# A change to a kernel

A Trainium2 kernel in raw Bass. Each change is traced through the code before it is run; then its result is given, and at the end why.

## The inputs

From the reference program:

~~~python
D_MODEL = 1024
BATCH = 1
SEQ = 1024
DEPTH = 1
DEC_BATCH = 8
DEC_SEQ = 1
PAST_LEN = 1024
PAGE_SIZE = 128
HEAD_DIM = 64
A_HEADS = 8
A_KV_HEADS = 4
A_GROUP = A_HEADS // A_KV_HEADS
D_ATTN = A_HEADS * HEAD_DIM
IDX_HEADS = 8
IDX_DIM = 64
TOPK_MAX = 256
Q_BLOCK = 128
N_BUCKETS = 32
MAX_DISTANCE = 128
H_HEADS = 8
H_KEY = 64
H_VAL = 64
D_HKEY = H_HEADS * H_KEY
D_HGRN = H_HEADS * H_VAL
HG_CHUNK = 64
D_MIX = D_ATTN + D_HGRN
EPS = 1e-6
SPLIT_WIDTHS = (D_ATTN, A_KV_HEADS * HEAD_DIM, A_KV_HEADS * HEAD_DIM, D_ATTN,
                IDX_HEADS * IDX_DIM, IDX_HEADS, IDX_DIM,
                D_HKEY, D_HKEY, D_HGRN, D_HGRN)
D_IN = sum(SPLIT_WIDTHS)
kernel_name = 'hymba_dsa_hgrn2_step'
F32 = jnp.float32
_drawn_inputs = setup_inputs
def setup_inputs(seed: int = 0) -> dict:
    key = jax.random.key(seed)
    ks = jax.random.split(key, 16)
    n_pages = PAST_LEN // PAGE_SIZE
    n_pool = (DEC_BATCH * n_pages * 5) // 4
    nrm = jax.random.normal
    page_table = jax.random.permutation(ks[0], n_pool)[:DEC_BATCH * n_pages]
    page_table = page_table.reshape(DEC_BATCH, n_pages).astype(jnp.int32)
    return {
        'x_prompt': nrm(ks[1], (BATCH, SEQ, D_MODEL), F32),
        'x_sample': nrm(ks[2], (DEC_BATCH, DEC_SEQ, D_MODEL), F32),
        'cache_k': nrm(ks[3], (DEPTH, n_pool, PAGE_SIZE, A_KV_HEADS, HEAD_DIM), F32),
        'cache_v': nrm(ks[4], (DEPTH, n_pool, PAGE_SIZE, A_KV_HEADS, HEAD_DIM), F32),
        'cache_ik': nrm(ks[5], (DEPTH, n_pool, PAGE_SIZE, IDX_DIM), F32),
        'state_hgrn': 0.5 * nrm(ks[6], (DEPTH, DEC_BATCH, H_HEADS, H_KEY, H_VAL), F32),
        'page_table': page_table,
        'rel_bias': 0.5 * nrm(ks[7], (N_BUCKETS, A_HEADS), F32),
        'ln_g': 1.0 + 0.1 * nrm(ks[8], (DEPTH, D_MODEL), F32),
        'w_in': nrm(ks[9], (DEPTH, D_MODEL, D_IN), F32) * D_MODEL ** -0.5,
        'q_norm_g': 1.0 + 0.1 * nrm(ks[10], (DEPTH, HEAD_DIM), F32),
        'k_norm_g': 1.0 + 0.1 * nrm(ks[11], (DEPTH, HEAD_DIM), F32),
        'hgrn_lb': nrm(ks[12], (DEPTH + 1, D_HKEY), F32),
        'hgrn_norm_g': 1.0 + 0.1 * nrm(ks[13], (DEPTH, H_VAL), F32),
        'w_out': nrm(ks[14], (DEPTH, D_MIX, D_MODEL), F32) * D_MIX ** -0.5,
    }
def setup_inputs(seed=0):
    import zlib
    import numpy as np
    out = dict(_drawn_inputs(seed))
    spreads = {}
    factors = {'rel_bias': 3.125, 'q_norm_g': 8.0}
    for name, (base, spread) in spreads.items():
        noise = np.random.default_rng([zlib.crc32(name.encode()), seed]).standard_normal(out[name].shape)
        drawn = base * np.exp(spread * noise) if base else spread * noise
        out[name] = __import__('jax').numpy.asarray(drawn.astype(out[name].dtype))
    for name, factor in factors.items():
        out[name] = (out[name] * factor).astype(out[name].dtype)
    return out
~~~

## The kernel

This version passes the check below. Parts that the changes do not touch are left out, as marked.

~~~python
import numpy as np
import concourse.bass as bass
from concourse import mybir
from contextlib import ExitStack
F32 = mybir.dt.float32
F32R = mybir.dt.float32r
BF16 = mybir.dt.bfloat16
F16 = mybir.dt.float16
I32 = mybir.dt.int32
ACT = mybir.ActivationFunctionType
ALU = mybir.AluOpType
AX = mybir.AxisListType
P = 128
D = 1024
KC = D // P
T = 1024
NT = T // P
SB = 8
TT = T + SB
PAST = 1024
NPG = PAST // P
NPOOL = 80
HD = 64
AH, KVH, IH, HH = 8, 4, 8, 8
NG = HH // 2
SUB = 32
NSUB = P // SUB
TOPK = 256
# ... lines 29 to 32 left out
NEAR = 2 * P
CONSTS_IN = 14 * 16
# ... lines 35 to 40 stand in the diff
UNITS = [("ix", 0), ("iq", 0), ("iq", 1), ("gh", 0), ("hg", 0), ("hv", 0), ("hv", 1),
         ("hg", 1), ("k", 0), ("q", 0), ("hg", 2), ("q", 1), ("gh", 1),
# ... lines 43 to 49 left out
HGRN_AT = KEYS_AT[-1] + 1
# ... lines 51 to 63 left out
    kind = UNITS[u][0] if u < NU else "out"
# ... lines 65 to 114 left out
def hymba_step(nc, x_prompt, x_sample, w_main, w_ix, cache_kt, cache_v, cache_ikt, state, pages,
# ... lines 116 to 118 left out
    with ExitStack() as ctx:
# ... lines 120 to 124 left out
        def sb(name, shape, dt=F32):
            off = cur[0]
            cur[0] += (size(shape, dt) + 31) // 32 * 32
            assert cur[0] <= 229344, (name, cur[0])
            return at(name, shape, dt, off)
# ... lines 130 to 146 left out
        IW = sb("index_weight", [NT + 1, IH])
        STAT = sb("x_stats", [4, NT + 1])
# ... lines 149 to 158 left out
        BITF = sb("bit_value", [ROUNDS])
        BITI = sb("bit", [ROUNDS], I32)
        CNT = sb("count", [7])
        NEED = sb("need", [7])
        U = sb("bits_so_far", [7], I32)
        XM = sb("sign_flip", [7], I32)
        CAND = sb("candidate", [7], I32)
        HIT = sb("bit_kept", [7], I32)
        SQK = sb("qk_square_sums", [3, NT + 1, 12])
        SHO = sb("ho_square_sums", [3, NT, 8])
        DE = sb("chunk_decay", [2, NT])
        PT_ = sb("page_table", [SB * NPG], I32)
        PGX = sb("index_page_rows", [SB // 2 * NPG], I32)
        ROWN = sb("row_in_page", [SB // 2 * NPG], I32)
        E8 = sb("row_select", [BR])
        E8H = sb("head_select", [BR])
# ... lines 175 to 181 stand in the diff
        RI = sb("row_sum_inv", [8])
        MN = sb("ho_sample_stats", [3])
# ... lines 184 to 187 left out
        XH = sb("xT_high", [KC, TT], F32R)
        XL = sb("xT_low", [KC, TT], F32R)
        QS, KA, KB, _ = over(XR0, ("qT_stack", [AH, TT], F32R), ("kT_high", [KVH, TT], F32R),
# ... lines 191 to 194 left out
        VP = [over(W0 + o, (f"page_values_{x}", [NPG, UW], F32))[0] for x, o in enumerate((8192, 24576, -8192, 0))]
        WH = sb("w_high", [2, KC, UW], F32R)
        WL = sb("w_low", [2, KC, UW], F32R)
        S0T, VBT, QHP, _e = over(W0 + 8192, ("state_in", [SB, NG, HD], F32), ("v_spread", [SB, NG, HD], F32),
                                 ("hq_padded", [SB * NG, BR], F32))
        OSM, _ = over(W0 + 16384, ("out_by_head", [SB, UW], F32))
        assert _e <= cur[0]
        S0 = cur[0]
        SC = sb("scores", [SCW])
        SCS = sb("scores_sample", [PAST + 32])
        R0_ = cur[0]
        RB = sb("relu", [2, T])
# ... lines 207 to 212 left out
        QR, KR, _ = over(S0 + SCW * 2, ("q_rows", [2, 512], F32), ("k_rows", [2, KVH, 2, HD], F32))
        SQ, _ = over(S0 + SCW * 2, ("square", [512], F32))
        XRS, YST, _ = over(S0 + SCW * 4, ("x_res", [2, UW], F32), ("y_rows", [2, UW], F32))
        MSKS, PTP, _e = over(S0 + SCW * 4, ("mask_sample", [PAST + 16], BF16), ("prob_T", [NPG, BR], F32))
        assert _e <= R0_, (_e, R0_)
        FB, QB, _ = over(R0_, ("decay_log", [T], F32), ("hq", [T], F32))
        PSM, _ = over(cur[0], ("prob_sample", [PAST + 4], F32))
        JK0 = cur[0]
        JK = sb("flag", [PAST + 8], F16)
# ... lines 222 to 225 left out
        JA, _ = over(JK0, ("square_junk", [D], BF16))
        AGR, _ = over(JK0, ("agate_in", [2, 512], F32))
# ... lines 228 to 236 left out
        QD, _ = over(_e - NT * P * 4, ("q_decayed_ref", [T], F32))
        assert _e <= cur[0], (_e, cur[0])
        AO, PB, _e = over(I0, ("attn_out", [NT + 1, 512], F32), ("prob", [3, T], F32))
        QPD, JKS, CUS, _ = over(I0, ("q_padded", [2, SB, BR], F32), ("flag_sample", [PAST + 8], F16),
                                ("flag_count_sample", [PAST + 8], F16))
        assert _e <= cur[0]
        TRF, ANT, _ = over(cur[0], ("causal_add_f", [P], F32), ("antidiagonal", [P], F32))
# ... lines 244 to 258 left out
        IQP, _ = over(ST_OFF + 2048, ("iq_padded", [4, BR], F32))
        RSM, _e = over(H0, ("relu_sample", [PAST + 1], F32))
# ... lines 261 to 266 left out
        def ps(bank, n=512, r=P, r0=0, o=0):
            return PSA[r0:r, bank * 512 + o:bank * 512 + o + n]
# ... lines 269 to 284 left out
        def rep(ap, n):
            return bass.AP(ap.tensor, ap.offset, [ap.ap[0], [0, n]] + list(ap.ap[1:]))
# ... lines 287 to 290 left out
        OH, REL, _ = over(ST_OFF, ("bucket_of_distance", [UL], F32), ("rel_bias", [AH], F32))
# ... lines 292 to 299 left out
        SIDE = {-1: [("products", 0)], 0: [("new_key", 0)], HGRN_AT: [("hgrn", 0)],
                SOFT_AT + 4: [("probs_T", 0)], SOFT_AT + 5: [("prob_new", 0)]}
        for n in range(2 * SB):
# ... lines 303 to 312 stand in the diff
            SIDE.setdefault(VALUES_AT[b], []).append(("values", b))
        for m, v in HIGH_AT.items():
            SIDE.setdefault(m, []).append(("weights", v))
        for x, m in enumerate(MIX_AT):
            SIDE.setdefault(m - 1, []).append(("mix_rows", x))
            SIDE.setdefault(m, []).append(("mix", x))
            SIDE.setdefault(m + 1, []).append(("mix_low", x))
        for y, m in enumerate(OUT_AT):
            SIDE.setdefault(m, []).append(("out", y))
            SIDE.setdefault(m + 1, []).append(("residual", y))
# ... lines 323 to 327 left out
        def inverse_root(eng, link, out, x, tmp, done=None):
            link(eng.tensor_scalar(out.bitcast(I32), x.bitcast(I32), -0.5, 1597463007.0, ALU.mult, ALU.add))
# ... lines 330 to 345 left out
        def split_half(gp, u, h):
            w = width(u)
            gp.wait_ge(s["weights_high_ready"], 2 * u + h + 1)
            for k in range(4):
                last = gp.tensor_tensor(WL[:, u % 2, 4 * h + k, 0:w], WR[:, h, k, 0:w],
                                        f(WH[:, u % 2, 4 * h + k, 0:w]), ALU.subtract)
# ... lines 352 to 355 left out
        def load_rows(sp, i):
# ... lines 357 to 364 left out
                sp.wait_ge(s[f"k_out{sl}"], 16 * (i // 2))
            sp.dma_start(KR[:, sl, :, 0, :], d_k[row0(i):row0(i) + P, :].rearrange("t (h d) -> t h d", d=HD))\
# ... lines 367 to 373 stand in the diff
            sp.wait_ge(s["qk_normed"], i + 1)
            sp.dma_start(k_prompt[0, 0, i * P:(i + 1) * P], KR[:, i % 2, :, 0, :]).then_inc(s[f"k_out{i % 2}"], 16)
        def key_buffer(n):
            return n % 4
        def load_key_pages(sp, n):
            b, first, x = n % SB, n // SB * 4, key_buffer(n)
            if n < 2:
                sp.wait_ge(s["weights_low_ready"], 2 * NU)
            elif n < 4:
                sp.wait_ge(s["job_done"], JOB0[NU])
            else:
                sp.wait_ge(s["sample_keys_done"], n - 3)
            pages_ = [sp.value_load(PT_[0:1, b * NPG + g:b * NPG + g + 1], min_val=0, max_val=NPOOL - 1)
                      for g in range(first, first + 4)]
            for g, page in enumerate(pages_):
                sp.dma_start(KP[x][:, :, g * P:(g + 1) * P], cache_kt[bass.ds(page, 1)].rearrange("a d j k -> (a d) j k"))\
                    .then_inc(s[f"key_pages_in{x}"], 16)
        def sp_last_unit(sp, q):
            if q >= 4 and q % 2 == 0:
# ... lines 393 to 402 stand in the diff
            if q == 8:
# ... lines 404 to 406 left out
            if q == 15:
# ... lines 408 to 411 left out
                for hh in range(2):
                    sp.dma_start(s_prompt[0, 0].rearrange("(j a) k v -> a k j v", a=2)[hh],
                                 ST[hh * HD:(hh + 1) * HD, :, hh * HD:(hh + 1) * HD]).then_inc(s["final_state_out"], 16)
# ... lines 415 to 419 left out
        def sp_tail(sp):
            def load_value_pages(b):
# ... lines 422 to 425 left out
                elif b < 4:
# ... lines 427 to 516 left out
        def gp_tail(gp, link):
# ... lines 518 to 521 left out
            def sample_state():
# ... lines 523 to 535 left out
                for hh in range(2):
                    ins = gp.tensor_scalar(bass.AP(QHP, hh * HD * w + hh, [[w, HD], [NG * BR + 8, SB], [BR + 2, NG]]),
                                           bass.AP(QSS, hh * HD * NG * SB, [[NG * SB, HD], [1, SB], [SB, NG]]),
                                           HD ** -0.5, 0.0, ALU.mult, ALU.add)
                    ins.then_inc(s["sample_hq_padded"], 1)
                    gp.wait_ge(s["sample_hq_padded"], hh + 1)
            def gain(x):
# ... lines 543 to 545 left out
                gp.tensor_tensor(hg, hg, rep(HNG[0:r, :], HH), ALU.mult).then_inc(s["gate_ready"], 1)
# ... lines 547 to 559 left out
            for hh in range(2):
                gp.dma_start(VBT[hh * HD:(hh + 1) * HD, :, :, :].rearrange("p b j v -> p (b j v)"),
                             bass.AP(d_hv, hh * SB * NG * HD, [[0, HD], [1, SB * NG * HD]])).then_inc(s["states_in"], 16)
# ... lines 563 to 613 left out
        def act_tail(act, link, high_w):
            def sample(kind, b):
# ... lines 616 to 622 left out
                elif kind == "mask" and b == 2:
                    act.wait_ge(s["sample_max_ready"], 1)
                    act.activation(PSM[0:BR, 0:PAST + 1], PSM[0:BR, 0:PAST + 1], ACT.Exp, scale=HD ** -0.5,
                                   bias=SMS[0:BR, 1:2], accum_out=SMS[0:BR, 2:3]).then_inc(s["sample_exp_ready"], 1)
# ... lines 627 to 633 left out
            for m in range(NA + 1):
                if m < NA:
# ... lines 636 to 639 left out
                    act.activation(PB[:, m % 3, 0:w], ps(2 * (m % 2), w), ACT.Exp, scale=-1.0, bias=NB[:, h:h + 1],
                                   accum_out=RS[:, t % 2, h:h + 1]).then_inc(s["probs_ready"], 1)
# ... lines 642 to 655 left out
        def dve_mask(dve, link, k, r, sc, w, flag, total, out):
            thr = CAND[0:r, k:k + 1].bitcast(F32)
            link(dve.tensor_scalar(flag[0:r, 0:w], sc, thr, None, ALU.is_equal))
            link(dve.tensor_tensor_scan(total[0:r, 0:w], flag[0:r, 0:w], flag[0:r, 0:w], 0.0, ALU.add, ALU.max))
            link(dve.scalar_tensor_tensor(total[0:r, 0:w], total[0:r, 0:w], NEED[0:r, k:k + 1], flag[0:r, 0:w],
                                          ALU.is_le, ALU.mult))
            link(dve.scalar_tensor_tensor(flag[0:r, 0:w], sc, thr, total[0:r, 0:w], ALU.is_gt, ALU.add))
            dve.tensor_scalar(out, flag[0:r, 0:w], -1.0, -NEG, ALU.add, ALU.mult).then_inc(s["masks_ready"], 1)
        def dve_norm(dve, link, chain, i):
# ... lines 665 to 671 left out
            dve.tensor_tensor(q, q, rep(QG[:, :], AH), ALU.mult)
            dve.tensor_tensor(KR[:, sl, :, 1, :], k, rep(KG[:, :], KVH), ALU.mult)
            dve.tensor_tensor(k, k, rep(KG[:, :], KVH), ALU.mult).then_inc(s["qk_normed"], 1)
        def dve_norm_sample(dve, link):
            dve.wait_ge(s["sample_rows_in"], 32)
            q = QRS[0:SB, :].rearrange("p (h d) -> p h d", d=HD)
            k = KRS[0:SB, :, 0, :]
            dve.tensor_tensor(q, q, bc(SQK[0:SB, 1, NT, 0:AH], HD), ALU.mult)
# ... lines 680 to 696 stand in the diff
            dve.wait_ge(s["k_rows_transposed"], i + 1)
            dve.tensor_copy(KA[:, :, c], k).then_inc(s["k_high_ready"], 1)
            dve.wait_ge(s["k_high_ready"], i + 1)
            dve.tensor_tensor(KB[:, :, c], k, f(KA[:, :, c]), ALU.subtract).then_inc(s["k_built"], 1)
            dve.wait_ge(s["q_high_ready"], i + 1)
            dve.tensor_tensor(QS[HD:P, 0:AH:2, c], lo, f(QS[0:HD, 0:AH:2, c]), ALU.subtract)
            dve.tensor_tensor(QS[0:HD, 1:AH:2, c], hi, f(QS[HD:P, 1:AH:2, c]), ALU.subtract).then_inc(s["q_built"], 1)
        def dve_rows(dve, link, chain):
# ... lines 705 to 707 left out
            link(dve.tensor_scalar(out.bitcast(I32), x.bitcast(I32), -0.5, 1597463007.0, ALU.mult, ALU.add))
# ... lines 709 to 712 left out
        def dve_builds(dve, link, chain):
            for i in range(NT):
# ... lines 715 to 723 stand in the diff
                    dve.tensor_tensor(BL[:, :, :], BRAW[:, :, :], f(BH[:, :, :]), ALU.subtract).then_inc(s["bias_low_ready"], 1)
        def dve_tail(dve, link):
# ... lines 726 to 734 left out
            def mix_low(x):
                i = ORDER[x]
                c = slice(row0(i), row0(i) + rows(i))
                for h in range(2):
                    dve.wait_ge(s["mix_high_ready"], 2 * x + h + 1)
                    src = ps(5 + h).rearrange("p (k t) -> p k t", t=P)[:, :, 0:rows(i)]
                    dve.tensor_tensor(XL[:, 4 * h:4 * h + 4, c], src, f(XH[:, 4 * h:4 * h + 4, c]), ALU.subtract)\
# ... lines 742 to 749 left out
            def sample(kind, b):
# ... lines 751 to 758 left out
                elif kind == "new_key":
                    dve.wait_ge(s["new_key_spread"], 1)
                    link(dve.tensor_tensor(HMT[0:BR, :], ps(7, AH, BR), HM[0:BR, 0:8], ALU.mult))
# ... lines 762 to 781 stand in the diff
                elif kind == "logits":
                    if b == 0:
# ... lines 784 to 787 left out
                elif kind == "mask":
                    dve.wait_ge(s["sample_mask_spread"], b + 1)
                    if b < 2:
                        dve.wait_ge(s["sample_half_copied"], 2)
                        c = slice(b * 512, (b + 1) * 512)
                        dve.tensor_tensor(PSM[0:BR, c], PSM[0:BR, c], ps(6, 512, BR), ALU.add).then_inc(s["sample_half_masked"], 1)
                    else:
                        dve.wait_ge(s["sample_half_masked"], 2)
                        dve.wait_ge(s["new_key_score_ready"], 1)
                        link(dve.tensor_tensor(PSM[0:BR, PAST:PAST + 1], SMS[0:BR, 3:4], ps(6, 1, BR), ALU.add))
                        link(dve.reduce_max(SMS[0:BR, 0:1], PSM[0:BR, 0:PAST + 1], axis=AX.X))
                        dve.tensor_scalar(SMS[0:BR, 1:2], SMS[0:BR, 0:1], -HD ** -0.5, None, ALU.mult)\
                            .then_inc(s["sample_max_ready"], 1)
                elif kind == "probs_T":
                    dve.wait_ge(s["sample_probs_transposed"], 1)
                    dve.tensor_copy(PTP[:, :, :].rearrange("p g n -> p (g n)"), ps(6)).then_inc(s["sample_probs_T_ready"], 1)
                    dve.tensor_scalar(DG[0:BR, :], IDN[0:BR, 0:BR], PSM[0:BR, PAST:PAST + 1], None, ALU.mult)\
                        .then_inc(s["new_prob_diag_ready"], 1)
                elif kind == "prob_new":
# ... lines 807 to 852 left out
        def pe_build(pe, i):
            pe.wait_ge(s["qk_normed"], i + 1)
# ... lines 855 to 870 left out
        def pe_tail(pe):
# ... lines 872 to 905 left out
            def values(m):
                t, h = tile(m), m % AH
                evacuated(m)
                if m == 0:
                    pe.wait_ge(s["values_in"], 16)
                    pe.wait_ge(s["intra_copied"], NT * NG)
                    pe.wait_ge(s["new_key_score_ready"], 1)
                if h == 0:
                    ge(pe, s["attn_out_ready"], NT - 1 - t)
                for b in range(t + 1):
                    last = pe.matmul(ps(7, HD, o=h * HD), PTS[:, m % 2, b, :], VT[:, b, h // 2 * HD:(h // 2 + 1) * HD],
# ... lines 917 to 946 left out
            def sample(kind, b):
                if kind == "new_key":
                    pe.wait_ge(s["new_key_products_ready"], 1)
                    pe.wait_ge(s["intra_copied"], NT * NG)
# ... lines 951 to 956 stand in the diff
                        pe.wait_ge(s["sample_q_ready"], 1)
# ... lines 958 to 964 left out
                    if b == 2 * SB - 1:
                        last.then_inc(s["sample_keys_done"], 1)
                        last = pe.matmul(ps(6, P, BR, o=512 - P), E8H[0:8, :], UT[0:8, P - 1:2 * P - 1], start=False, stop=True)
# ... lines 968 to 970 left out
                elif kind == "mask":
# ... lines 972 to 979 left out
                elif kind == "probs_T":
# ... lines 981 to 984 left out
                elif kind == "prob_new":
                    pe.wait_ge(s["sample_probs_T_ready"], 1)
                    pe.wait_ge(s["new_prob_diag_ready"], 1)
                    pe.matmul(ps(6, BR, SB), HM[0:BR, 8:16], DG[0:BR, :], start=True, stop=True).then_inc(s["new_prob_spread"], 1)
# ... lines 989 to 1029 left out
        def _(sp):
# ... lines 1031 to 1040 left out
            for hh in range(2):
                sp.dma_start(PGX[hh * HD:(hh + 1) * HD, :].rearrange("p (a g) -> p a g", g=NPG),
                             bass.AP(pages.tensor, hh * NPG, [[0, HD], [2 * NPG, SB // 2], [1, NPG]])).then_inc(s["page_rows_in"], 16)
# ... lines 1044 to 1059 left out
            for u in range(3, NU):
# ... lines 1061 to 1084 left out
                if kind == "hv":
                    ge(sp, s["job_copied"], JOB0[u + 1])
                    for hh in range(2):
                        src = HV[0:SB, NT, a * UW:(a + 1) * UW].rearrange("b (j h v) -> b h j v", h=2, v=HD)
                        sp.dma_start(d_hv.ap()[hh, :, 2 * a:2 * a + 2, :], src[:, hh]).then_inc(s["hv_out"], 16)
# ... lines 1090 to 1096 left out
        def _(gp):
            chain = [0]
            def link(ins):
                chain[0] += 1
                ins.then_inc(s["gp_chain"], 1)
                gp.wait_ge(s["gp_chain"], chain[0])
            gp.memset(IQP[:, :, :], 0.0).then_inc(s["init_gp"], 1)
            gp.memset(RM[:, :], 1.0).then_inc(s["init_gp"], 1)
            gp.wait_ge(s["init_gp"], 2)
            gp.memset(RM[:, 0:T:P], 0.0).then_inc(s["init_gp"], 1)
            def prep(j):
# ... lines 1108 to 1147 left out
                for x in range(4):
                    t = slice(x * 2 * P, (x + 1) * 2 * P)
                    last = gp.tensor_tensor(QI[:, t], QI[:, t], QB[:, t], ALU.mult)
                last.then_inc(s["prep_done"], 1)
            def chunk(kind, j, c):
# ... lines 1153 to 1156 left out
                elif kind == "out":
# ... lines 1158 to 1161 left out
            def load_index_keys(bp):
                if bp == 3:
                    gp.wait_ge(s["x_transposed"], 2 * KC)
                for g in range(NPG):
                    ge(gp, s[f"index_pages_in{bp}"], 16 * g)
                    dst = IKT2[:, g * P:(g + 1) * P] if bp == 3 else IKT[:, bp, g * P:(g + 1) * P]
                    col = bp * NPG + g
                    gp.indirect_dma_start(dst, None, cache_ikt.rearrange("a d k -> (a d) k"),
# ... lines 1170 to 1175 stand in the diff
            split_w(gp, 0)
            split_w(gp, 1)
            gp.wait_ge(s["page_rows_in"], 32)
            link(gp.tensor_scalar(PGX[:, :], PGX[:, :], float(HD), 0.0, ALU.mult, ALU.add))
# ... lines 1180 to 1190 left out
            for u in range(2, NU):
                if u > 3 and u + 1 < NU and u not in HGU[1:] and u - 2 not in HGU:
                    split_w(gp, u + 1)
                if u == 3:
                    for t in range(2, NT):
                        gp.wait_ge(s["index_scores_added"], 24 + 4 * (t - 1))
                        diag = SC[:, SC0[t] + P * t:SC0[t] + P * (t + 1)]
                        gp.affine_select(out=diag, in_=diag, compare_op=ALU.is_ge, fill=UNSEEN, base=0,
                                         pattern=[[-1, P]], channel_multiplier=1).then_inc(s["index_scores_causal"], 1)
                    split_w(gp, u + 1)
                if u == 4:
                    gp.wait_ge(s["sample_index_ready"], 1)
                    gp.wait_ge(s["index_products_ready"], len(ITEMS))
                    gp.wait_ge(s["bias_table_ready"], 1)
                    gp.wait_ge(s["early_outputs_stored"], 32)
                    gp.memset(ATB[:, :, :, :], 0.0)
# ... lines 1207 to 1213 stand in the diff
                    for event in EVENTS.get(n, ()):
                        chunk(*event)
# ... lines 1216 to 1219 left out
        def _(act):
            chain = [0]
            def link(ins):
                chain[0] += 1
                ins.then_inc(s["act_chain"], 1)
                act.wait_ge(s["act_chain"], chain[0])
            def squares(i):
# ... lines 1227 to 1229 left out
                act.activation(JA[0:r, :], x_buf(i)[0:r], ACT.Square,
                               accum_out=STAT[0:r, 0, i:i + 1]).then_inc(s["x_squares_ready"], 1)
# ... lines 1232 to 1277 left out
            def chunk(kind, j, c):
# ... lines 1279 to 1295 left out
                else:
# ... lines 1297 to 1301 left out
                    for hh in range(2):
                        act.activation(ps(4, HD, o=P + hh * HD), ps(4, HD, o=hh * HD), ACT.Square, scale=HD ** -0.5,
                                       accum_out=SHO[:, 0, c, 2 * j + hh:2 * j + hh + 1])
                    act.activation(HO[:, c, :], ps(4, P), ACT.Copy, scale=HD ** -0.5).then_inc(s["chunk_output_copied"], 1)
            staged = [0]
            def evac(unit, q):
# ... lines 1308 to 1313 left out
                if kind == "iq":
# ... lines 1315 to 1320 left out
                    if c == 2:
                        act.wait_ge(s["init_gp"], 1)
# ... lines 1323 to 1347 left out
                elif kind in STAGED:
# ... lines 1349 to 1352 left out
                    if kind in ("q", "k"):
                        h0 = AH if kind == "k" else a * 4
                        for h in range(4):
                            last = act.activation(ps(bank, HD, r, o=UW + h * HD), ps(bank, HD, r, o=h * HD), ACT.Square,
                                                  accum_out=SQK[0:r, 0, i, h0 + h:h0 + h + 1])
                    staged[0] += 1
                last.then_inc(s["job_copied"], 1)
            def index_rows():
# ... lines 1361 to 1370 left out
                act.wait_ge(s["bias_table_ready"], 1)
# ... lines 1372 to 1395 left out
            for u in (0, *range(2, NU)):
# ... lines 1397 to 1400 left out
                for q in range(len(jobs(u))):
# ... lines 1402 to 1411 left out
                    if n == SAMPLE_AT:
                        act.wait_ge(s["early_outputs_stored"], 32)
                        act.wait_ge(s["sample_index_done"], 4)
                        act.activation(RSM[0:BR, :], ps(4, PAST + 1, BR), ACT.Relu).then_inc(s["sample_index_relu"], 1)
# ... lines 1416 to 1436 left out
        def _(dve):
            chain = [0]
            def link(ins):
                chain[0] += 1
                ins.then_inc(s["dve_chain"], 1)
                dve.wait_ge(s["dve_chain"], chain[0])
            dve.memset(STAT[:, 0, :], 1.0)
            dve.memset(SQK[:, 0, :, :], 1.0)
            dve.memset(CNT[:, :], 0.0)
            dve.memset(TRI[:, 0:P], 0.0)
            dve.memset(U[:, :], 0).then_inc(s["init_dve"], 1)
            dve.wait_ge(s["init_dve"], 1)
            def x_roots(g):
                c = slice(3 * g, 3 * g + 3)
# ... lines 1451 to 1453 left out
                link(dve.tensor_scalar(y.bitcast(I32), x.bitcast(I32), -0.5, 1597463007.0, ALU.mult, ALU.add))
# ... lines 1455 to 1465 left out
            def low_x(c, ks):
                t0, cw = CHUNKS[c]
                for k in ks:
                    dve.wait_ge(s["x_high_ready"], KC * c + k + 1)
                    dve.scalar_tensor_tensor(XL[:, k, t0:t0 + cw], ps(4 + k % 4, cw), LG[:, k:k + 1],
                                             f(XH[:, k, t0:t0 + cw]), ALU.mult, ALU.subtract).then_inc(s["x_low_ready"], 1)
# ... lines 1472 to 1477 stand in the diff
                dve.wait_ge(s["job_copied"], n + 1)
                if u == UIX:
                    hi = min(T - t0, cw)
                    for stack in (IB[0:HD, t0:t0 + hi], IA[HD:P, t0:t0 + hi]):
                        last = dve.tensor_tensor(stack, ps(BANK[n], hi, HD), f(IA[0:HD, t0:t0 + hi]), ALU.subtract)
                else:
                    lo, hi = max(2 * P - t0, 0), min(T - t0, cw)
                    j = 2 * UNITS[u][1] + i
                    dst = slice(t0 + lo - 2 * P, t0 + hi - 2 * P)
                    dve.tensor_tensor(IQS[HD:P, 2 * j, dst], ps(BANK[n], hi - lo, HD, o=lo), f(IQS[0:HD, 2 * j, dst]),
                                      ALU.subtract)
                    last = dve.tensor_tensor(IQS[0:HD, 2 * j + 1, dst], ps(BANK[n], hi - lo, P, HD, lo),
                                             f(IQS[HD:P, 2 * j + 1, dst]), ALU.subtract)
                last.then_inc(s["index_low_ready"], 1)
            def add_scores(m):
                t, h = ITEMS[m]
                w = P * (t + 1)
                sc = SC[:, SC0[t]:SC0[t] + w]
                dve.wait_ge(s["index_relu_ready"], m + 1)
                if h == 0:
                    ins = dve.tensor_scalar(sc, RB[:, m % 2, 0:w], IW[:, t, h:h + 1], None, ALU.mult)
                else:
                    dve.wait_ge(s["index_scores_added"], m)
                    ins = dve.scalar_tensor_tensor(sc, RB[:, m % 2, 0:w], IW[:, t, h:h + 1], sc, ALU.mult, ALU.add)
                ins.then_inc(s["index_scores_added"], 1)
            def index_weights():
                dve.wait_ge(s["index_weights_spread"], 1)
# ... lines 1505 to 1518 stand in the diff
                chain[0] += 6
                link(dve.tensor_scalar(XM[:, 0:6], CNT[:, 0:6], float(TOPK), -1.0, ALU.is_lt, ALU.mult))
            tiles = [(t - 2, SC[:, SC0[t]:SC0[t] + P * (t + 1)], P * (t + 1)) for t in range(2, NT)]
            def count(threshold, op, done):
                for k, sc, w in tiles:
                    dve.tensor_scalar(JK[:, 0:w], sc, threshold(k), None, op, ALU.add,
                                      accum_out=CNT[:, k:k + 1]).then_inc(s["dve_chain"], 1)
                    dve.wait_ge(s["dve_chain"], done + k + 1)
            def rounds(a, b):
                start = chain[0]
                with dve.Fori(a, b) as it:
                    done = (it - a) * 9 + start
                    dve.scalar_tensor_tensor(CAND[:, 0:6], U[:, 0:6], BITI[:, bass.ds(it, 1)], XM[:, 0:6],
                                             ALU.bitwise_or, ALU.bitwise_xor).then_inc(s["dve_chain"], 1)
                    dve.wait_ge(s["dve_chain"], done + 1)
                    count(lambda k: CAND[:, k:k + 1].bitcast(F32), ALU.is_ge, done + 1)
                    dve.tensor_scalar(HIT[:, 0:6], CNT[:, 0:6], float(TOPK), BITF[:, bass.ds(it, 1)],
                                      ALU.is_ge, ALU.mult).then_inc(s["dve_chain"], 1)
                    dve.wait_ge(s["dve_chain"], done + 8)
                    dve.tensor_tensor(U[:, 0:6], U[:, 0:6], HIT[:, 0:6], ALU.bitwise_or).then_inc(s["dve_chain"], 1)
# ... lines 1539 to 1561 left out
            for u in (0, 2, 3):
                for q, (v, form, i, c) in enumerate(jobs(u)):
# ... lines 1564 to 1582 left out
            scan(2)
            rounds(28, ROUNDS)
# ... lines 1585 to 1595 stand in the diff
        def _(pe):
            def transpose_x(c, ks):
# ... lines 1598 to 1606 left out
            def chunk(kind, j, c):
# ... lines 1608 to 1623 left out
                elif kind == "keys":
                    pe.wait_ge(s["intra_copied"], n + 1)
                    ge(pe, s["state_part_decayed"], n)
                    pe.matmul(ps(5, P), KTN[:, n % 2, :], v, start=True, stop=True).then_inc(s["state_part_ready"], 1)
                else:
# ... lines 1629 to 1635 stand in the diff
                    pe.wait_ge(s["intra_masked"], n + 1)
                    for hh in range(2):
                        last = pe.matmul(ps(4, HD, o=hh * HD), ATB[:, n % 2, hh, :], v[:, hh * HD:(hh + 1) * HD],
                                         start=False, stop=hh == 1)
                    last.then_inc(s["chunk_output_ready"], 1)
            def index_item(m):
# ... lines 1642 to 1650 left out
                for c0 in range(0, P * (t + 1), 512):
                    w = min(512, P * (t + 1) - c0)
                    for kk, stack in enumerate((IA, IB)):
# ... lines 1654 to 1656 left out
            def index_rows():
                pe.wait_ge(s["job_copied"], IX_JOBS)
                pe.wait_ge(s["x_low_ready"], KC * 3)
                for g, (lo, hi) in enumerate(((0, 5), (5, NT + 1))):
                    for i in range(lo, hi):
                        last = pe.transpose(ps(6 + g, XW, rows(i), o=(i - lo) * XW), IXT[0:XW, row0(i):row0(i) + rows(i)],
                                            IDN[0:XW, 0:XW])
# ... lines 1664 to 1669 stand in the diff
                pe.wait_ge(s["new_index_keys_ready"], 1)
                for bp in range(4):
# ... lines 1672 to 1676 left out
                        .then_inc(s["sample_index_done"], 1)
            def sample_index_sum():
# ... lines 1679 to 1685 stand in the diff
                for q, (u, form, i, c) in enumerate(jobs(group)):
                    w, sl = width(u), u % 2
# ... lines 1688 to 1699 left out
                    for k in range(KC):
# ... lines 1701 to 1705 left out
                        for x, ww in ((XH, WH), (XL, WH), (XH, WL)):
                            first, final = k == 0 and x is XH and ww is WH, k == KC - 1 and ww is WL
                            if form == "T":
                                t0, cw = CHUNKS[c]
                                m_ = XW if u == UIX else P
                                last = pe.matmul(ps(BANK[n], cw, m_), ww[:, sl, k, i * P:i * P + m_], x[:, k, t0:t0 + cw],
                                                 start=first, stop=final)
# ... lines 1713 to 1740 left out
    for kind, a in UNITS:
# ... lines 1742 to 1777 left out
def kernel(**inputs):
# ... lines 1779 to 1805 left out
    for name, a in data.items():
        a = np.ascontiguousarray(a)
        arrays[f"in_{name}"] = a
        args.append(nc.dram_tensor(f"in_{name}", a.shape, mybir.dt.from_np(a.dtype), kind="ExternalInput").ap())
    for i, shape in enumerate(_OUTS):
        args.append(nc.dram_tensor(f"out_{i}", shape, F32, kind="ExternalOutput").ap())
# ... lines 1812 to 1814 left out
~~~

## The check

Each version is built for the chip and then run in the instruction-level simulator with its race detector on. The run must end, and the outputs must be finite and agree with the reference within bounds. A version can fail by a data race, a semaphore race, a deadlock, NaN or inf, wrong values, a read of memory that it has not written, or a refusal by the build. The simulator fills memory that was never written with NaN and refuses most reads of bytes that still belong to an earlier tile. The race detector takes semaphore waits and drains, with what follows from them, as order. Queue order serves between TensorE's matmuls and transposes, except in the row-tile case below; on another engine it does not order a compute instruction's write after an earlier compute instruction's read, whatever the distance. It also counts as data races, when nothing orders them, two engines on one PSUM bank and 32-partition quadrant, reads included; two matmuls from different row tiles of one tiling mode into one bank and quadrant; and two Pool instructions in which different Q7 cores both read or both write the same 16 partitions, the cores being counted from each operand's start partition. A wait on an engine's compute instruction covers its earlier compute instructions. Most reads of SBUF or PSUM bytes last written under another tensor's name are refused, padding included.

## Change 1, to the kernel above

~~~diff
--- before.py
+++ after.py
@@ -35,6 +35,10 @@
 UL = 383
 ROUNDS = 31
 BR = SB * AH
+NCAND = 8
+SHIFTS = [28, 25, 23, 20, 17, 14, 11, 8, 5, 2, 0]
+AGAIN = {1: 0, 9: 1}
+SROUNDS = len(SHIFTS)
 def rows(i):
     return P if i < NT else SB
 CHUNKS = [(0, 384), (384, 384), (768, 264)]
@@ -175,7 +179,11 @@
         HM = sb("head_mask", [2 * SB + 2])
         E8B = sb("row_select_b", [BR], BF16)
         IWC = sb("index_weight_col", [1])
-        WSEL = sb("index_weight_sel", [SB])
+        WSEL = sb("index_weight_sel", [NCAND * SB])
+        CBI = sb("candidate_bits", [SROUNDS + 1], I32)
+        SAME = sb("same_row", [BR], BF16)
+        KEEP = sb("bits_to_keep", [2], I32)
+        FLG = sb("enough", [1], BF16)
         HMT = sb("head_mask_tmp", [SB])
         NB = sb("neg_max", [8])
         RS = sb("row_sum", [2, 8])
@@ -303,10 +311,10 @@
             SIDE.setdefault(KEYS_AT[n], []).append(("keys", n))
             if n % SB == SB - 1:
                 SIDE[KEYS_AT[n]].append(("logits", n // SB))
-        for r, m in enumerate((0, 1, 1, 2, 2, 3, 3, 4, 4, 5, 5, 6, 6, 7, 7, 8)):
-            SIDE.setdefault(m, []).append(("round", ROUNDS - 16 + r))
+        for r in range(SROUNDS + 1):
+            SIDE.setdefault(r, []).insert(0, ("round", r))
         for m in range(5):
-            SIDE.setdefault(9 + m, []).append(("sample_mask", m))
+            SIDE.setdefault(SROUNDS + m, []).append(("sample_mask", m))
         for c, m in enumerate(MASK_AT):
             SIDE.setdefault(m, []).append(("mask", c))
         for b in range(SB):
@@ -367,7 +375,7 @@
                 .then_inc(s[f"qk_rows_in{sl}"], 16)
             sp.dma_start(QR[:, sl, :], d_q[row0(i):row0(i) + P, :]).then_inc(s[f"qk_rows_in{sl}"], 16)
         def load_sample_rows(sp):
-            sp.wait_ge(s["qk_normed"], 6)
+            sp.wait_ge(s["qk_normed"], 3)
             sp.dma_start(KRS[0:SB, :, 0, :], d_k[T:TT, :].rearrange("t (h d) -> t h d", d=HD)).then_inc(s["sample_rows_in"], 16)
             sp.dma_start(QRS[0:SB, :], d_q[T:TT, :]).then_inc(s["sample_rows_in"], 16)
         def store_keys(sp, i):
@@ -393,10 +401,10 @@
                 store_keys(sp, (q - 4) // 2)
             if q >= 5 and q % 2 == 1 and (q - 1) // 2 < NT:
                 load_rows(sp, (q - 1) // 2)
-            if q == 11:
+            if q == 9:
                 load_sample_rows(sp)
-            if q in (10, 12):
-                load_key_pages(sp, (q - 10) // 2)
+            if q in (0, 2):
+                load_key_pages(sp, q // 2)
             if q == 14:
                 sp.wait_ge(s["sample_qk_normed"], 1)
                 sp.dma_start(k_sample[0, :, 0], KRS[0:SB, :, 0, :]).then_inc(s["early_outputs_stored"], 16)
@@ -680,17 +688,25 @@
             link(dve.tensor_tensor(k, k, bc(SQK[0:SB, 1, NT, AH:12], HD), ALU.mult))
             dve.tensor_tensor(q, q, rep(QG[0:SB, :], AH), ALU.mult)
             dve.tensor_tensor(k, k, rep(KG[0:SB, :], KVH), ALU.mult).then_inc(s["sample_qk_normed"], 1)
-        def sample_round(dve, link, b, flag):
-            if b == 0:
-                link(dve.tensor_scalar(flag, SCS[0:SB, 0:PAST + 1], 0.0, None, ALU.is_ge, ALU.add, accum_out=CNT[0:SB, 6:7]))
-                link(dve.tensor_scalar(XM[0:SB, 6:7], CNT[0:SB, 6:7], float(TOPK), -1.0, ALU.is_lt, ALU.mult))
-            link(dve.scalar_tensor_tensor(CAND[0:SB, 6:7], U[0:SB, 6:7], BITI[0:SB, b:b + 1], XM[0:SB, 6:7],
+        def sample_sign(dve, link):
+            link(dve.tensor_scalar(JK[HD:P, 0:PAST + 1], SCS[HD:P, 0:PAST + 1], 0.0, None, ALU.is_ge, ALU.add,
+                                   accum_out=CNT[HD:P, 6:7]))
+            link(dve.tensor_scalar(XM[HD:P, 6:7], CNT[HD:P, 6:7], float(TOPK), -1.0, ALU.is_lt, ALU.mult))
+        def sample_try(dve, link, r):
+            link(dve.scalar_tensor_tensor(CAND[HD:P, 6:7], U[HD:P, 6:7], CBI[HD:P, r:r + 1], XM[HD:P, 6:7],
                                           ALU.bitwise_or, ALU.bitwise_xor))
-            link(dve.tensor_scalar(flag, SCS[0:SB, 0:PAST + 1], CAND[0:SB, 6:7].bitcast(F32), None,
-                                   ALU.is_ge, ALU.add, accum_out=CNT[0:SB, 6:7]))
-            link(dve.tensor_scalar(HIT[0:SB, 6:7], CNT[0:SB, 6:7], float(TOPK), BITF[0:SB, b:b + 1],
-                                   ALU.is_ge, ALU.mult))
-            link(dve.tensor_tensor(U[0:SB, 6:7], U[0:SB, 6:7], HIT[0:SB, 6:7], ALU.bitwise_or))
+            link(dve.tensor_scalar(JKS[HD:P, 0:PAST + 1], SCS[HD:P, 0:PAST + 1], CAND[HD:P, 6:7].bitcast(F32), None,
+                                   ALU.is_ge, ALU.add, accum_out=CNT[HD:P, 6:7]))
+            dve.tensor_scalar(FLG[HD:P, :], CNT[HD:P, 6:7], float(TOPK), None, ALU.is_ge).then_inc(s["sample_flags_ready"], 1)
+        def sample_keep(dve, link, r):
+            dve.wait_ge(s["sample_flags_summed"], r + 1)
+            link(dve.tensor_scalar(HIT[HD:P, 6:7], ps(6, 1, P, HD, r), 2.0 ** SHIFTS[r], None, ALU.mult))
+            if r in AGAIN:
+                x = AGAIN[r]
+                link(dve.scalar_tensor_tensor(U[HD:P, 6:7], U[HD:P, 6:7], HIT[HD:P, 6:7], KEEP[HD:P, x:x + 1],
+                                              ALU.bitwise_or, ALU.bitwise_and))
+            else:
+                link(dve.tensor_tensor(U[HD:P, 6:7], U[HD:P, 6:7], HIT[HD:P, 6:7], ALU.bitwise_or))
         def dve_build(dve, i):
             c, lo, hi = q_parts(i)
             k = ps(2, 512).rearrange("p (j t) -> p j t", t=P)
@@ -715,9 +731,7 @@
                 dve_build(dve, i)
                 if i + 2 < NT:
                     dve_norm(dve, link, chain, i + 2)
-                if i < 3:
-                    sample_round(dve, link, 12 + i, JK[0:SB, 0:PAST + 1])
-                if i == 4:
+                if i == 2:
                     dve_norm_sample(dve, link)
                 if i == NT - 3:
                     dve.wait_ge(s["bias_high_ready"], 1)
@@ -762,20 +776,24 @@
                     link(dve.reduce_sum(IWC[0:BR, :], HMT[0:BR, :], axis=AX.X))
                     dve.tensor_tensor(SMS[0:BR, 3:4], IWC[0:BR, :], ps(7, 1, BR, o=8), ALU.add).then_inc(s["new_key_score_ready"], 1)
                 elif kind == "round":
-                    sample_round(dve, link, b, JKS[0:SB, 0:PAST + 1])
+                    if b > 0:
+                        sample_keep(dve, link, b - 1)
+                    if b < SROUNDS:
+                        sample_try(dve, link, b)
                 elif kind == "sample_mask":
-                    flag, total = JKS[0:SB, 0:PAST + 1], CUS[0:SB, 0:PAST + 1]
-                    sc, thr = SCS[0:SB, 0:PAST + 1], CAND[0:SB, 6:7].bitcast(F32)
+                    r = slice(HD, HD + SB)
+                    flag, total = JKS[r, 0:PAST + 1], CUS[r, 0:PAST + 1]
+                    sc, thr = SCS[r, 0:PAST + 1], CAND[r, 6:7].bitcast(F32)
                     if b == 0:
-                        link(dve.tensor_tensor(CAND[0:SB, 6:7], U[0:SB, 6:7], XM[0:SB, 6:7], ALU.bitwise_xor))
-                        link(dve.tensor_scalar(flag, sc, thr, None, ALU.is_gt, ALU.add, accum_out=CNT[0:SB, 6:7]))
-                        link(dve.tensor_scalar(NEED[0:SB, 6:7], CNT[0:SB, 6:7], -1.0, float(TOPK), ALU.mult, ALU.add))
+                        link(dve.tensor_tensor(CAND[r, 6:7], U[r, 6:7], XM[r, 6:7], ALU.bitwise_xor))
+                        link(dve.tensor_scalar(flag, sc, thr, None, ALU.is_gt, ALU.add, accum_out=CNT[r, 6:7]))
+                        link(dve.tensor_scalar(NEED[r, 6:7], CNT[r, 6:7], -1.0, float(TOPK), ALU.mult, ALU.add))
                     elif b == 1:
                         link(dve.tensor_scalar(flag, sc, thr, None, ALU.is_equal))
                     elif b == 2:
                         link(dve.tensor_tensor_scan(total, flag, flag, 0.0, ALU.add, ALU.max))
                     elif b == 3:
-                        link(dve.scalar_tensor_tensor(total, total, NEED[0:SB, 6:7], flag, ALU.is_le, ALU.mult))
+                        link(dve.scalar_tensor_tensor(total, total, NEED[r, 6:7], flag, ALU.is_le, ALU.mult))
                     else:
                         link(dve.scalar_tensor_tensor(flag, sc, thr, total, ALU.is_gt, ALU.add))
                         dve.tensor_scalar(MSKS[0:SB, 0:PAST + 1], flag, -1.0, -NEG, ALU.add, ALU.mult).then_inc(s["masks_ready"], 1)
@@ -951,6 +969,10 @@
                     pe.matmul(ps(7, AH, BR), E8[0:8, :], SN[0:SB, :], start=True, stop=True)
                     pe.matmul(ps(7, 1, BR, o=8), E8H[0:8, :], UT[0:8, 2 * P - 1:2 * P], start=True, stop=True)\
                         .then_inc(s["new_key_spread"], 1)
+                elif kind == "round" and b > 0:
+                    pe.wait_ge(s["sample_flags_ready"], b)
+                    pe.matmul(ps(6, 1, P, HD, b - 1), SAME[HD:P, :], FLG[HD:P, :], start=True, stop=True)\
+                        .then_inc(s["sample_flags_summed"], 1)
                 elif kind == "keys":
                     c, x = b // SB, key_buffer(b)
                     if b == 0:
@@ -1170,6 +1192,7 @@
                                           bass.IndirectOffsetOnAxis(ap=PGX[:, col:col + 1], axis=0))\
                         .then_inc(s[f"index_pages_in{bp}"], 16)
             gp.wait_ge(s["init_gp"], 3)
+            gp.iota(CBI[:, SROUNDS:SROUNDS + 1], [[0, 1]], base=0, channel_multiplier=1).then_inc(s["init_gp"], 1)
             for hh in range(2):
                 link(gp.iota(ROWN[hh * HD:(hh + 1) * HD, :], [[0, SB // 2 * NPG]], base=0, channel_multiplier=1))
             gp.wait_ge(s["x_scale_ready"], 3)
@@ -1207,7 +1230,7 @@
                     gp.memset(QT[:, :, :], 0.0)
                     gp.memset(TMP[:, :, :], 0.0)
                     gp.memset(ST[:, :, :], 0.0).then_inc(s["init_gp"], 1)
-                    gp.wait_ge(s["init_gp"], 4)
+                    gp.wait_ge(s["init_gp"], 5)
                 if u - 1 in HGU:
                     prep(HGU.index(u - 1))
                 for n in range(JOB0[u], JOB0[u + 1]):
@@ -1472,6 +1495,13 @@
             def constants():
                 dve.wait_ge(s["const_in"], CONSTS_IN)
                 dve.tensor_copy(BITI[:, :], BITF[:, :])
+                dve.wait_ge(s["init_gp"], 4)
+                number = CBI[:, SROUNDS:SROUNDS + 1]
+                for x, r in ((0, 2), (1, SROUNDS - 1)):
+                    dve.memset(KEEP[:, x:x + 1], -2 ** (SHIFTS[r] + 3))
+                link(dve.tensor_scalar(number, number, 56, None, ALU.bitwise_and))
+                for r in range(SROUNDS):
+                    dve.tensor_scalar(CBI[:, r:r + 1], number, float(SB), 2.0 ** (SHIFTS[r] - 3), ALU.max, ALU.mult)
                 dve.tensor_tensor(OML[:, :], LBR[:, 0, :], LBR[:, 1, :], ALU.subtract).then_inc(s["init_dve"], 1)
             def low_index(n, u, i, c):
                 t0, cw = CHUNKS[c]
@@ -1505,14 +1535,15 @@
                 dve.wait_ge(s["const_in"], CONSTS_IN)
                 link(dve.tensor_tensor(HMT[0:BR, :], ps(7, IH, BR), HM[0:BR, 0:8], ALU.mult))
                 link(dve.reduce_sum(IWC[0:BR, :], HMT[0:BR, :], axis=AX.X))
-                dve.tensor_scalar(WSEL[0:BR, :], HM[0:BR, 8:16], IWC[0:BR, 0:1], None, ALU.mult)\
+                dve.wait_ge(s["bias_table_ready"], 2)
+                link(dve.tensor_copy(SAME[HD:P, :], ps(5, BR, P, HD)))
+                dve.memset(SAME[HD:HD + SB, :], 0.0)
+                dve.tensor_scalar(WSEL[0:BR, :].rearrange("p (c b) -> p c b", b=SB), rep(HM[0:BR, 8:16], NCAND),
+                                  IWC[0:BR, 0:1], None, ALU.mult)\
                     .then_inc(s["index_weights_selected"], 1)
-            def sample_rounds(a, b):
-                for n in range(a, b):
-                    sample_round(dve, link, n, JK[0:SB, 0:PAST + 1])
             def sample_scores():
                 dve.wait_ge(s["sample_index_summed"], 1)
-                dve.tensor_copy(SCS[0:SB, 0:PAST + 1], ps(4, PAST + 1, SB)).then_inc(s["sample_index_ready"], 1)
+                dve.tensor_copy(SCS[HD:P, 0:PAST + 1], ps(4, PAST + 1, P, HD)).then_inc(s["sample_index_ready"], 1)
             def search():
                 dve.wait_ge(s["index_scores_causal"], 6)
                 count(lambda k: 0.0, ALU.is_ge, chain[0])
@@ -1585,11 +1616,10 @@
             dve.wait_ge(s["sample_index_ready"], 1)
             masks()
             dve_rows(dve, link, chain)
-            sample_rounds(0, 3)
+            sample_sign(dve, link)
             dve_norm(dve, link, chain, 0)
             scan(3)
             dve_norm(dve, link, chain, 1)
-            sample_rounds(3, 12)
             dve_builds(dve, link, chain)
             dve_tail(dve, link)
         @block.tensor
@@ -1629,7 +1659,7 @@
                     ge(pe, s["state_updated"], n)
                     ge(pe, s["chunk_output_copied"], n)
                     if n == 0:
-                        pe.wait_ge(s["init_gp"], 4)
+                        pe.wait_ge(s["init_gp"], 5)
                     if c == 0:
                         pe.wait_ge(s["prep_done"], j + 1)
                     pe.matmul(ps(4, P), QI[:, c * P:(c + 1) * P], ST[:, j, :], start=True, stop=False)
@@ -1664,6 +1694,7 @@
                     last.then_inc(s["index_rows_transposed"], 1)
                 pe.wait_ge(s["const_in"], CONSTS_IN)
                 pe.matmul(ps(4, UL, AH), REL[0:32, :], OH[0:32, :], start=True, stop=True).then_inc(s["bias_table_ready"], 1)
+                pe.matmul(ps(5, BR, P, HD), E8H[0:8, :], E8H[0:8, :], start=True, stop=True).then_inc(s["bias_table_ready"], 1)
             def sample_index():
                 pe.wait_ge(s["index_relu_ready"], len(ITEMS))
                 pe.wait_ge(s["const_in"], CONSTS_IN)
@@ -1679,7 +1710,7 @@
                 pe.wait_ge(s["sample_index_relu"], 1)
                 pe.wait_ge(s["index_weights_selected"], 1)
                 for c, w in ((0, 512), (1, 512), (2, 1)):
-                    last = pe.matmul(ps(4 + c, w, SB), WSEL[0:BR, :], RSM[0:BR, c * 512:c * 512 + w], start=True, stop=True)
+                    last = pe.matmul(ps(4 + c, w, P, HD), WSEL[0:BR, :], RSM[0:BR, c * 512:c * 512 + w], start=True, stop=True)
                 last.then_inc(s["sample_index_summed"], 1)
             def unit(group):
                 begun = set()
~~~

### Trace

1. Hunks in order.
- Constants: `NCAND`, 11 `SHIFTS`, `AGAIN`, `SROUNDS`.
- Buffers: `WSEL` grows from 8 to 64 floats. `CBI`, `SAME`, `KEEP` and `FLG` are new.
- `SIDE`: rounds 0..11 go at m = 0..11, and sample_mask moves from 9..13 to 11..15.
- SP: the sample-row load waits for `qk_normed` 3 at q 9. Key pages 0 and 1 move to q 0 and 2.
- DVE: `sample_round` becomes sign/try/keep on partitions 64..127. The build rounds go, and the sample norm moves to i == 2.
- Mask rows move to 64..71.
- PE: the round matmul goes to bank 6, partitions 64..127.
- Pool: one iota, so `init_gp` totals 5.
- `constants`, `index_weights` (bank 5) and `sample_scores` (banks 4..6, upper half) change, as do two `init_gp` waits. There is a second `bias_table_ready` increment, and the sum matmul writes 64 rows.

2. Candidate arithmetic. `iota` gives p, and `bitwise_and` 56 on p = 64+8c+b gives 8c. `max 8` then `2^(s-3)` gives c·2^s, with c = 0 mapped to 2^s. First round, s = 28: 56·2^25 = 7·2^28, which fits int32. Middle, s = 14: c·2^14. Last, s = 0: 8c·0.125 = c. All are exact in fp32. Whether the builder takes the integer immediate 56 as raw bits the Trainium skill only partly says: immediates are raw patterns in bit-vector mode. A Python int is the natural form for that.

3. Do the overlapping rounds corrupt bits? Shift 25 covers bits 25..27 and shift 23 covers 23..25. `AGAIN[1]=0` applies `KEEP[0] = -2^26` after r = 1, clearing bit 25 before it is tried again. Shift 2 covers 2..4 and shift 0 covers 0..2. `KEEP[1] = -8` after r = 9 clears bit 2. Could a threshold be NaN? The highest value in round 2 is 0x7E000000 | 7·2^23 = 0x7F800000, which is inf and not NaN. On the flipped side, ~0x00800000 is -FLT_MAX. Candidate 0 avoids ~0. Bits 30..0 are covered.

4. Row mapping. `E8H` selects the head, column n with n % 8 = h, as its use with `UT` indicates. So E8Hᵀ·E8H joins rows with equal p % 8, which is the sample b. Rows 64..71 of `SAME` are zeroed, so the sum counts c = 1..7. `WSEL` viewed as (c b), with `rep(HM[0:BR, 8:16], NCAND)`, yields output row 8c+b on partition 64+8c+b. The mask reads rows 64..71, which receive the same `U` because every `SAME` column survives.

5. Round handshake. At m = 0 DVE runs try(0) and `sample_flags_ready` becomes 1. At m = 1 PE waits 1 and writes bank 6 column 0, making summed 1. DVE's keep(0) waits 1, then try(1) raises flags to 2. At m = 11 PE waits 11 and writes column 10, and keep(10) waits 11. `FLG` is rewritten only after the matching sum, so PE's read is ordered. PE writes column b-1 only after flags b, and those follow keep(b-2)'s linked read, so the round write and the round read never meet on the bank. `CNT` is rewritten behind that same wait.

6. Could the cross waits deadlock within a step? PE needs DVE's step b-1 and DVE needs PE's step b. That is the dependence shape of `new_prob_diag_ready` at SOFT_AT+4 feeding PE at +5 and `new_prob_spread` returning. The main-loop lines are left out, so this is probable but not closed.

7. Bank 6 neighbours. The key logits use `ps(6, ..., BR)`, quadrants 0 and 1; the rounds use quadrants 2 and 3. `start=True` clears only the written quadrants, so the open key groups keep their bits. PE's `new_key` at m = 0 waits for `intra_copied` NT*NG ahead of round 1, which covers earlier chunk use. The mix steps use full banks 5 and 6, where they would also destroy the key logits, so they cannot sit among the key steps. `MIX_AT` itself is left out.

8. Bank 5 for `SAME`. PE writes it after `x_low_ready` KC*3, so the x transposes there have been read. DVE waits for `bias_table_ready` 2. What next writes bank 5? Index items for t = 2, 3 are at most 512 wide. The wait `24 + 4 * (t - 1)` shows t = 4 first at m = 8, where a second bank begins. By then the score adds that feed `RB` reuse lie behind the linked copy, if `index_weights` precedes them; the call is left out. The copy and `memset` of `SAME` are linked. The ACT wait for 1 is met by the bias matmul, since PE completes in order.

9. Pool. `CBI`'s iota spans all 128 partitions; `ROWN`'s second iota starts at 64, so its cores differ from `CBI`'s there. The first `ROWN` iota uses the same cores as `CBI` and is linked, and that wait covers the `CBI` iota. `init_gp`: IQP 1, RM 2, RM 3, iota 4, ST 5. DVE's wait for 4 and the two waits for 5 match; no printed wait keeps 4 for the state.

10. SP. At q 9, `load_rows(4)` is issued, then the sample rows after `qk_normed` 3. DVE at i = 2 runs norm 4 (`qk_normed` 5) and then the sample norm, so both loads precede their need. Why was it 6? The old rounds wrote `JK` until i = 2, ahead of norm 5. Now the last `JK` write is the sign pass, before norm 1, so 3 covers an overlay there. Key pages at q 0 keep the wait `weights_low_ready` 2*NU, and PE needs those weights for this unit anyway.

11. Overlays. `JKS` lies at I0+4096..6160 and `CUS` up to 8240, overlapping `AO` tiles 2, 3 and 4. Attention starts at tile 7, so m ≤ 15 touches tiles 7 and 6. `MSKS` shares bytes with `SCS` but is written on partitions 0..7 while scores sit on 64..127. Every flag row read was written in full first. In `sample_mask`, both SBUF inputs start at 64.

12. The mask's consumer. `masks_ready` now rises at m = 15 rather than 13. `MASK_AT` is left out; a value under 15 might stall, but the sample mask is added only after all key logits, so it is likely later.

13. Legality and space. The round matmul is bf16 by bf16, K = 64 at row 64, output at 64. `WSEL` gives M = 64. `HIT` is an int32 pointer scalar, like `BITI`. Growth is 224+64+128+32+32 = 480 bytes. The total cannot be formed. Semaphore creation is left out.

14. Weighing. No fault follows from the printed lines. The riskiest new access is the bank 6 column shared by PE and DVE, closed by `pe.wait_ge(s["sample_flags_ready"], b)` with `dve.wait_ge(s["sample_flags_summed"], r + 1)`. The remaining doubts are the unseen placements, chiefly `MASK_AT`, and the space total. The forecast is a pass.

Verdict before the run: it passes the check (chance of passing: 77 in 100).

### Result

The version passed the check. It also gave the right result on a Trainium2 chip.

## Why change 1 passed

A near version produced NaN or inf:

~~~text
NonfiniteError: candidate_72 has 2 nan elements, 1.5625%
~~~

From that version to this one (the hunks that bear on the fault; 10 others are left out):

~~~diff
--- before.py
+++ after.py
@@ -36,6 +36,7 @@
 ROUNDS = 31
 BR = SB * AH
-NCAND = P // SB
-SHIFTS = [28] + [24 - 4 * r for r in range(7)]
+NCAND = 8
+SHIFTS = [28, 25, 23, 20, 17, 14, 11, 8, 5, 2, 0]
+AGAIN = {1: 0, 9: 1}
 SROUNDS = len(SHIFTS)
 def rows(i):
@@ -688,22 +690,22 @@
             dve.tensor_tensor(k, k, rep(KG[0:SB, :], KVH), ALU.mult).then_inc(s["sample_qk_normed"], 1)
         def sample_sign(dve, link):
-            link(dve.tensor_scalar(JK[:, 0:PAST + 1], SCS[:, 0:PAST + 1], 0.0, None, ALU.is_ge, ALU.add, accum_out=CNT[:, 6:7]))
-            link(dve.tensor_scalar(XM[:, 6:7], CNT[:, 6:7], float(TOPK), -1.0, ALU.is_lt, ALU.mult))
+            link(dve.tensor_scalar(JK[HD:P, 0:PAST + 1], SCS[HD:P, 0:PAST + 1], 0.0, None, ALU.is_ge, ALU.add,
+                                   accum_out=CNT[HD:P, 6:7]))
+            link(dve.tensor_scalar(XM[HD:P, 6:7], CNT[HD:P, 6:7], float(TOPK), -1.0, ALU.is_lt, ALU.mult))
         def sample_try(dve, link, r):
-            link(dve.scalar_tensor_tensor(CAND[:, 6:7], U[:, 6:7], CBI[:, r:r + 1], XM[:, 6:7],
+            link(dve.scalar_tensor_tensor(CAND[HD:P, 6:7], U[HD:P, 6:7], CBI[HD:P, r:r + 1], XM[HD:P, 6:7],
                                           ALU.bitwise_or, ALU.bitwise_xor))
-            link(dve.tensor_scalar(JKS[:, 0:PAST + 1], SCS[:, 0:PAST + 1], CAND[:, 6:7].bitcast(F32), None,
-                                   ALU.is_ge, ALU.add, accum_out=CNT[:, 6:7]))
-            dve.tensor_scalar(FLG[:, :], CNT[:, 6:7], float(TOPK), None, ALU.is_ge).then_inc(s["sample_flags_ready"], 1)
+            link(dve.tensor_scalar(JKS[HD:P, 0:PAST + 1], SCS[HD:P, 0:PAST + 1], CAND[HD:P, 6:7].bitcast(F32), None,
+                                   ALU.is_ge, ALU.add, accum_out=CNT[HD:P, 6:7]))
+            dve.tensor_scalar(FLG[HD:P, :], CNT[HD:P, 6:7], float(TOPK), None, ALU.is_ge).then_inc(s["sample_flags_ready"], 1)
         def sample_keep(dve, link, r):
             dve.wait_ge(s["sample_flags_summed"], r + 1)
-            first, unit = (2.0, 2.0 ** (SHIFTS[0] - 1)) if r == 0 else (1.0, 2.0 ** SHIFTS[r])
-            link(dve.tensor_scalar(HIT[:, 6:7], ps(7, 1, o=504 + r), first, unit, ALU.subtract, ALU.mult))
-            ins = dve.tensor_tensor(U[:, 6:7], U[:, 6:7], HIT[:, 6:7], ALU.bitwise_or)
-            if r == SROUNDS - 1:
-                ins.then_inc(s["sample_flags_ready"], 1)
-                dve.wait_ge(s["sample_flags_ready"], SROUNDS + 1)
+            link(dve.tensor_scalar(HIT[HD:P, 6:7], ps(6, 1, P, HD, r), 2.0 ** SHIFTS[r], None, ALU.mult))
+            if r in AGAIN:
+                x = AGAIN[r]
+                link(dve.scalar_tensor_tensor(U[HD:P, 6:7], U[HD:P, 6:7], HIT[HD:P, 6:7], KEEP[HD:P, x:x + 1],
+                                              ALU.bitwise_or, ALU.bitwise_and))
             else:
-                link(ins)
+                link(dve.tensor_tensor(U[HD:P, 6:7], U[HD:P, 6:7], HIT[HD:P, 6:7], ALU.bitwise_or))
         def dve_build(dve, i):
             c, lo, hi = q_parts(i)
@@ -1497,9 +1498,9 @@
                 dve.wait_ge(s["init_gp"], 4)
                 number = CBI[:, SROUNDS:SROUNDS + 1]
-                link(dve.tensor_scalar(CBI[:, 0:1], number, 112, None, ALU.bitwise_and))
-                link(dve.tensor_scalar(number, number, 120, None, ALU.bitwise_and))
-                link(dve.tensor_scalar(CBI[:, 0:1], CBI[:, 0:1], 2.0 ** (SHIFTS[0] - 4), 0.0, ALU.mult, ALU.add))
-                for r in range(1, SROUNDS):
-                    link(dve.tensor_scalar(CBI[:, r:r + 1], number, 2.0 ** (SHIFTS[r] - 3), 0.0, ALU.mult, ALU.add))
+                for x, r in ((0, 2), (1, SROUNDS - 1)):
+                    dve.memset(KEEP[:, x:x + 1], -2 ** (SHIFTS[r] + 3))
+                link(dve.tensor_scalar(number, number, 56, None, ALU.bitwise_and))
+                for r in range(SROUNDS):
+                    dve.tensor_scalar(CBI[:, r:r + 1], number, float(SB), 2.0 ** (SHIFTS[r] - 3), ALU.max, ALU.mult)
                 dve.tensor_tensor(OML[:, :], LBR[:, 0, :], LBR[:, 1, :], ALU.subtract).then_inc(s["init_dve"], 1)
             def low_index(n, u, i, c):
~~~

The easiest place to break is candidate 0. `sample_try` forms `(U | CBI) ^ XM` and reads it as fp32. `XM` is -1 for a sample with fewer than 256 non-negative scores, so zero bits over `U` = 0 give ~0 = 0xFFFFFFFF, a NaN.

The near version built round 0 from `number, 112, None, ALU.bitwise_and`, which is 0 on partitions 0 to 15. Those hold two candidates for each sample. One negative-threshold sample then gives two NaNs in 128 values, exactly the message's 2 elements and 1.5625%. The message names no round, so round 0 is likely.

Here `float(SB), 2.0 ** (SHIFTS[r] - 3), ALU.max, ALU.mult` gives candidate 0 the bits of candidate 1. Round 0 then tests at least 2^28, and ~0x10000000 is finite. `SAME[HD:HD + SB, :]` is zeroed, so candidate 0 does not enter the count.

The shifts protect the later rounds. `SHIFTS` 28, 25, 23 settle the whole exponent. By round 2 the lowest flipped candidate is ~0x00800000 = -FLT_MAX, which all 1025 finite scores pass, so `U` is at least 0x00800000 before mantissa bits are tried. On the unflipped side 0x7F800000 is inf, which finite scores do not reach. The rule is the fp32 bit format applied to the code.

The trace in hindsight. Steps 2 and 3 decided it: `max 8` and "Candidate 0 avoids ~0" name what the near version lacked. Step 3 stopped at round 2; it did not show that `U` stays at or above 0x00800000 in the mantissa rounds.

Step 3 has one wrong operand: "0x7E000000 | 7·2^23". `KEEP[0]` = -2^26 has cleared bit 25, so `U` enters at most as 0x7C000000; the result 0x7F800000 stands.

Step 8 says that the copy and the `memset` of `SAME` are linked. Only the copy is; the `memset` follows it, and the later increment of `index_weights_selected` covers both.

Step 14 ranked the bank 6 handshake above this risk.

Steps 6, 7, 8, 10, 12 and 13 leaned on left-out lines. The pass settles, for the checker, the PE and DVE placement, `MASK_AT`, the `index_weights` call, the space total and the immediate 56. The chip result is separate evidence for the output values.

To carry over. When a search builds fp32 thresholds from bit patterns, work out the zero candidate and the extreme candidates of each round on both the plain and the sign-flipped side, and check that none that can be formed has a full exponent (NaN or inf).
